# A change to a kernel

A Trainium2 kernel in raw Bass. Each change is traced through the code before it is run; then its result is given, and at the end why.

## The inputs

From the reference program:

~~~python
D_MODEL = 1024
BATCH = 1
SEQ = 256
DEPTH = 2
GRID_W = 64
CTX_LEN = 256
D_MIX = 1024
HEAD_DIM = 64
EPS = 1e-6
A_GROUPS = 4
A_WIDTH = A_GROUPS * HEAD_DIM
CHUNK = 128
B_HEADS = 8
B_KV_HEADS = 2
B_GROUP = B_HEADS // B_KV_HEADS
B_WIDTH = B_HEADS * HEAD_DIM
B_KV_WIDTH = B_KV_HEADS * HEAD_DIM
Q_BLOCK = 128
ATTN_SCALE = HEAD_DIM ** -0.5
ROPE_THETA = 10000.0
HALF_ROT = HEAD_DIM // 2
ROPE_FREQS = HALF_ROT // 2
C_HEADS = 4
C_WIDTH = C_HEADS * HEAD_DIM
M_CHUNK = 128
F_BIAS_LO = 3.0
F_BIAS_HI = 6.0
SPLIT_SIZES = (A_WIDTH, A_WIDTH, A_WIDTH,
               B_WIDTH, B_KV_WIDTH, B_KV_WIDTH, B_WIDTH,
               C_WIDTH, C_WIDTH, C_WIDTH, C_WIDTH, C_WIDTH, 4 * C_HEADS)
D_IN = 3 * A_WIDTH + 2 * B_WIDTH + 2 * B_KV_WIDTH + 5 * C_WIDTH + 4 * C_HEADS
N_MIXERS = 4
N_HEADS = D_MODEL // HEAD_DIM
RMS_EPS = 1e-6
NEG_INF = -1e30
ATTN_QBLOCK = 128
MOBA_BLOCK = 256
MOBA_TOPK = 3
MOBA_QCHUNK = 32
MLA_HEADS = N_HEADS
MLA_Q_LORA = 3 * D_MODEL // 8
def setup_inputs(seed=0):
    out = dict(first_inputs(seed))
    for name, value in second_inputs(seed + 1).items():
        if name != "x":
            out[name + "_2"] = value
    return out
def setup_inputs(seed=0):
    import zlib
    import numpy as np
    out = dict(_drawn_inputs(seed))
    spreads = {}
    factors = {'b_ada': 4.994,
     'g_norm': 6.622,
     'b_s': 8.0,
     'g_q': 8.0,
     'g_k': 8.0,
     'g_head': 8.0,
     'norm_mix_2': 5.507,
     'norm_final_2': 2.846,
     'b_q_norm_2': 8.0,
     'b_kv_norm_2': 8.0,
     'ffn_conv_b_2': 3.706}
    for name, (base, spread) in spreads.items():
        noise = np.random.default_rng([zlib.crc32(name.encode()), seed]).standard_normal(out[name].shape)
        drawn = base * np.exp(spread * noise) if base else spread * noise
        out[name] = jnp.asarray(drawn.astype(out[name].dtype))
    for name, factor in factors.items():
        out[name] = (out[name] * factor).astype(out[name].dtype)
    return out
~~~

## The kernel

This version passes the check below. Parts that the changes do not touch are left out, as marked.

~~~python
from contextlib import ExitStack
import numpy as np
import concourse.bass as bass
from concourse import mybir
F32 = mybir.dt.float32
F32R = mybir.dt.float32r
ALU = mybir.AluOpType
ACT = mybir.ActivationFunctionType
AXX = mybir.AxisListType.X
P = 128
D = 1024
KD = D // P
SEQ, CTX = 256, 256
T = SEQ + CTX
TT = T // P
HD = 64
CHUNK = 2048
EPS = 1e-6
NEG = -1e30
GRID_W = 64
THETA = 10000.0
FF = 2816
NF = FF // 256
# ... lines 24 to 28 left out
    at = 0
# ... lines 30 to 36 left out
CON = {}
def _con_layout():
    at = 0
# ... lines 40 to 47 left out
def shape_constants():
    c = np.zeros((P, NCON), np.float32)
    def put(name, a, rows=slice(0, P)):
        lo, hi = CON[name]
# ... lines 52 to 61 left out
    used = (gate_row | max_row)[:, None]
# ... lines 63 to 84 left out
    inv = (np.float32(THETA) ** (-np.arange(0, 64, 2, dtype=np.float32) / 64)).astype(np.float32)
# ... lines 86 to 88 left out
    inv = (np.float32(THETA) ** (-np.arange(0, 32, 2, dtype=np.float32) / 32)).astype(np.float32)
# ... lines 90 to 112 left out
class Signals:
    def __init__(self, nc, ctx, known):
        self.nc, self.ctx, self.known = nc, ctx, known
        self.sems, self.value, self.reached, self.raiser = {}, {}, {}, {}
        self.seen, self.alias = {}, {}
    def sem(self, kind):
        if kind not in self.sems:
            self.sems[kind] = self.ctx.enter_context(self.nc.semaphore(kind))
            self.value[kind] = 0
        return self.sems[kind]
    def raises(self, key, by=1):
        sem = self.sem(key[0])
        self.value[key[0]] += by
        assert key not in self.reached, key
        self.reached[key] = self.value[key[0]]
        return sem, by
    def when(self, key):
        return self.sem(key[0]), 1 if self.known is None else self.known[key]
    def due(self, eng, *keys):
        points = []
        for key in keys:
# ... lines 134 to 137 left out
            elif key is not None:
                sem, value = self.when(key)
# ... lines 140 to 144 left out
class Use:
    def __init__(self, mem, name, n, fill, free, before):
        self.mem, self.empty = mem, before
        kind = name.rstrip("0123456789")
        self.full = (f"{kind}_filled_by_{fill}", name, n)
        self.read = {who: (f"{kind}_read_by_{who}", name, n) for who in free}
        self.freed = list(self.read.values())
class Buffer:
    def __init__(self, name, mem):
        self.name, self.mem, self.n, self.before = name, mem, 0, []
    def take(self, fill, free):
        u = Use(self.mem, self.name, self.n, fill, free, self.before)
        self.n += 1
        self.before = u.freed
        return u
class Ring:
    def __init__(self, name, mems):
        self.buffers, self.n = [Buffer(f"{name}{i}", m) for i, m in enumerate(mems)], 0
    def take(self, fill, free=("dve",)):
        self.n += 1
        return self.buffers[(self.n - 1) % len(self.buffers)].take(fill, free)
    def last_reads(self):
        return [k for b in self.buffers for k in b.before]
class Stage:
    def __init__(self, name):
        self.name = name
# ... lines 171 to 177 stand in the diff
        kdup_read, gm_mixed = [None], {}
        def sb(name, shape, dt=F32):
            return ctx.enter_context(nc.sbuf_tensor(name, shape, dt))
        X = sb("X", [P, KD, T])
        OPH, OPL = sb("OPH", [P, KD, T], F32R), sb("OPL", [P, KD, T], F32R)
        RAW, SPLIT, TILES = 3, 2, 8
# ... lines 184 to 187 left out
        V = sb("V", [P, NVEC])
        PROJ = sb("PROJ", [P, 21 * T])
# ... lines 190 to 194 left out
        TWIN = [sb(f"TILE{2 * i}", [P, 2, 512]) for i in range(TILES // 2)]
        TILE = [TWIN[i // 2][:, i % 2] for i in range(TILES)]
# ... lines 197 to 199 left out
        BS = sb("BS", [P, 2, 2, P])
        WST = sb("WST", [P, 4, P])
        MOD = sb("MOD", [P, 2, 24, 2])
# ... lines 203 to 206 left out
        EPST = sb("EPST", [P, 1])
        STATE = sb("STATE", [P, 2, 4, 2, HD + 1])
        STAT = sb("STAT", [P, 8, 2, 4])
# ... lines 210 to 236 left out
        FCOL = VA[:].rearrange("p a b c -> p (a b c)")[:, 0:4]
        ident = con_("ident")
# ... lines 239 to 286 left out
        HALF = CHUNK // 2
        def split_hi(act, upto):
            while done["hi"] < min(upto, len(split_list)):
# ... lines 290 to 295 left out
                for h in range(2):
                    part = slice(h * HALF, (h + 1) * HALF)
                    nc.scalar.activation(c.w[0][:, part], c.raw[:, part], ACT.Copy).then_inc(*raises(c.hi[h]))
                done["hi"] += 1
        def split_lo(dve, upto):
            while done["lo"] < min(upto, len(split_list)):
# ... lines 302 to 307 left out
                for h in range(2):
                    part = slice(h * HALF, (h + 1) * HALF)
                    for point in due(dve, c.hi[h]):
                        dve.wait_ge(*point)
                    nc.vector.tensor_tensor(c.w[1][:, part], c.raw[:, part], c.w[0][:, part].bitcast(F32),
                                                 ALU.subtract).then_inc(*raises(c.lo[h]))
                done["lo"] += 1
        def products(out, w, x, start, stop, skip=False):
            nc.tensor.matmul(out, w[0], x[0], start=start, stop=False, skip_group_check=skip)
            nc.tensor.matmul(out, w[0], x[1], start=False, stop=False, skip_group_check=skip)
            return nc.tensor.matmul(out, w[1], x[0], start=False, stop=stop, skip_group_check=skip)
# ... lines 319 to 323 left out
        def stage(name):
            stages.append(Stage(name))
            return stages[-1]
        LN_EXP = "natural_log_exp_and_others"
        class AdaPair:
# ... lines 329 to 334 left out
            def multiply(self, e, n):
# ... lines 336 to 343 left out
                mm.then_inc(*raises(c.used))
# ... lines 345 to 355 left out
            def add_bias(self, e):
# ... lines 357 to 368 left out
                nc.vector.tensor_tensor(made, x, bias, ALU.add).then_inc(*raises(u.read["dve"]))
# ... lines 370 to 542 left out
        def norm(name, src, nk, n, width, ready, gain, shift=None, dst=0, op_free=None, in_place=False,
                 gain_ready=None):
# ... lines 545 to 621 left out
            def act(e):
                act_sum(e)
                if not in_place:
                    act_operand(e)
# ... lines 626 to 663 left out
        def scaled_operand(name, src, nk, gain, ready, op_free, lo, dst=0, summed=None, gain_ready=None):
# ... lines 665 to 704 left out
            def act(self, e, k):
                for point in due(e, self.op_free, self.ready[k]):
                    e.wait_ge(*point)
                nc.scalar.activation(OPH[:, k, 0:self.n], self.blocks[k], ACT.Copy).then_inc(
                    *raises(("y_hi_made", self.name, k)))
            def dve(self, e, k):
                for point in due(e, self.op_free, self.ready[k], ("y_hi_made", self.name, k)):
                    e.wait_ge(*point)
                nc.vector.tensor_tensor(OPL[:, k, 0:self.n], self.blocks[k], OPH[:, k, 0:self.n].bitcast(F32),
                                        ALU.subtract).then_inc(*raises(("y_lo_made", self.name, k)))
# ... lines 715 to 780 left out
            def act(e):
                split_ahead(e, "act", first.s + 2)
                for j in jobs[s.begun:]:
                    empty_bank(e, "act", j)
            def dve(e):
                split_ahead(e, "dve", first.s + 2)
                for j in jobs[s.begun:]:
                    empty_bank(e, "dve", j)
# ... lines 789 to 796 left out
        def cols(c, k, lo, n, width=256):
# ... lines 798 to 808 left out
        def tm_parts(c, lo, n, tts, at=0, first_token=0):
# ... lines 810 to 892 left out
                def act(e):
                    for point in due(e, u.full):
                        e.wait_ge(*point)
                    nc.scalar.activation(VB[:], u.mem[:].rearrange("p (t n) -> p t n", n=P), ACT.Copy).then_inc(
                        *raises(u.read["act"]))
# ... lines 898 to 909 left out
                def dve(e):
                    for point in due(e, u.full, ("gate_b_loaded",)):
                        e.wait_ge(*point)
                    nc.vector.tensor_tensor(GATE[:], u.mem[:, 0:64].rearrange("p (t n) -> p t n", n=16),
                                            GB[:, l, :].unsqueeze(1).broadcast_to([P, TT, 16]),
                                            ALU.add).then_inc(*raises(u.read["dve"]))
# ... lines 916 to 927 left out
        class HeadNorms:
# ... lines 929 to 935 left out
            def square(self, b):
                l, (at, m, g, ready), st = self.l, self.blocks[b], stage(f"qk{self.l}_square")
                t = self.t[b] = small.take("act", ("dve",))
                def act(e):
                    for point in due(e, ready, t.empty):
                        e.wait_ge(*point)
                    nc.scalar.activation(t.mem[:, 0:m], proj(at)[:, 0, 0:m], ACT.Square).then_inc(*raises(t.full))
                st.act = act
            def scale(self, b):
# ... lines 945 to 951 left out
                def act(e):
# ... lines 953 to 955 left out
                    nc.scalar.activation(t.mem[:, 0:m], tot.mem[:, 0:m], ACT.Ln, bias=EPST[:, 0:1],
                                         scale=1.0 / HD).then_inc(*raises(tot.read["act"]))
                    for point in due(e, tot.freed):
                        e.wait_ge(*point)
                    nc.scalar.activation(t.mem[:, 0:m], t.mem[:, 0:m], ACT.Exp, scale=-0.5).then_inc(
                        *raises(("head_factor", l, b)))
                def dve(e):
                    for point in due(e, ("head_factor", l, b)):
                        e.wait_ge(*point)
                    x = proj(at)[:, 0, 0:m]
                    nc.vector.scalar_tensor_tensor(x, x, g, t.mem[:, 0:m], ALU.mult, ALU.mult).then_inc(
                        *raises(("head_scaled", l, b)))
# ... lines 968 to 1000 left out
            def rotate(self, b):
# ... lines 1002 to 1010 left out
                def dve(e):
                    for point in due(e, turned.full):
                        e.wait_ge(*point)
                    nc.vector.tensor_tensor(t.mem[:, 0:SEQ], turned.mem[:, 0:SEQ], con_("sin1"), ALU.mult).then_inc(
                        *raises(turned.read["dve"]))
                    nc.vector.tensor_tensor(x, x, con_("cos1"), ALU.mult).then_inc(*tick("dve"))
                    for point in due(e, turned.freed):
                        e.wait_ge(*point)
# ... lines 1019 to 1024 stand in the diff
                self.name, self.parts, self.v, self.ready, self.v_ready = name, parts, v, ready, v_ready
                self.turned_by, self.masked_by, self.lo = turned_by, masked_by, lo
                self.S, self.E, self.T, self.O, self.full = {}, {}, {}, {}, {}
                self.twin = twin[1]
            def take_step(self, n):
                what, p = n
                if what == "score":
                    self.S[p] = [b.take("pe", ("act",)) for b in banks[2:4]]
                    self.E[p] = [b.take("act", ("pe",)) for b in tile.buffers[2 * (p % 4):2 * (p % 4) + 2]]
# ... lines 1034 to 1041 left out
            def block(self, k):
                return self.O[k].freed
            def pe_step(self, e, n):
                what, p = n
                if what == "score":
# ... lines 1047 to 1049 left out
                    for i, heads in enumerate(pairs_):
                        for b in range(2):
                            at, n = (0, P) if b == 0 else (P, SEQ)
                            for r, (q, k) in enumerate(heads):
                                mm = nc.tensor.matmul(self.S[p][r].mem[:, at:at + n], q[:, b * P:(b + 1) * P], k[:, 0:n],
                                                      start=i == 0 and b == 0,
                                                      stop=i == len(pairs_) - 1 and self.masked_by == "dve",
                                                      skip_group_check=True)
                                if i == len(pairs_) - 1 and b and self.masked_by == "dve":
                                    mm.then_inc(*raises(self.S[p][r].full))
                    if self.masked_by == "pe":
                        for point in due(e, ("mask_blocks_set",)):
                            e.wait_ge(*point)
                        for r in range(2):
                            own = self.S[p][r].mem.rearrange("p (a b) -> p a b", b=2 * P)[:, :, 0:P]
                            nc.tensor.matmul(own, MASK[0], MASK[1].unsqueeze(1).broadcast_to([P, 2, P]), start=False,
                                             stop=True, skip_group_check=True).then_inc(*raises(self.S[p][r].full))
# ... lines 1067 to 1074 left out
                if what == "weigh":
                    for point in due(e, self.full[p], self.O[p].empty, self.v_ready(p)):
                        e.wait_ge(*point)
                    for at, n, kb in ((0, SEQ, 0), (SEQ, P, 1)):
                        for r in range(2):
                            rows = slice(64 * r, 64 * r + 64)
                            mm = nc.tensor.matmul(self.O[p].mem[rows, SEQ - n:SEQ], self.v(kb, 2 * p + r),
                                                  self.E[p][r].mem[:, at:at + n], start=kb == 0, stop=kb == 1,
                                                  skip_group_check=True)
# ... lines 1084 to 1086 left out
            def dve_step(self, e, what, p):
# ... lines 1088 to 1098 left out
                if what == "norm":
                    for point in due(e, self.S[p][1].read["act"]):
                        e.wait_ge(*point)
                    nc.vector.reciprocal(STAT[:, p, 1, 0:4], STAT[:, p, 1, 0:4]).then_inc(
# ... lines 1103 to 1105 left out
                if what == "out":
# ... lines 1107 to 1109 left out
                    nc.vector.tensor_tensor(OPL[:, p, self.lo:self.lo + SEQ], o.mem[:, 0:SEQ],
                                            OPH[:, p, self.lo:self.lo + SEQ].bitcast(F32), ALU.subtract).then_inc(
                        *raises(o.read["dve"]))
            def act_step(self, e, what, p):
                if what == "exp":
                    for b, (at, n) in enumerate(((0, P), (P, SEQ))):
                        for r in range(2):
# ... lines 1117 to 1119 left out
                            nc.scalar.activation(self.E[p][r].mem[:, at:at + n], self.S[p][r].mem[:, at:at + n], ACT.Exp,
                                                 bias=STAT[:, p, 0, i:i + 1], accum_out=STAT[:, p, 1, i:i + 1]).then_inc(
# ... lines 1122 to 1124 left out
                if what == "out":
# ... lines 1126 to 1128 left out
                    nc.scalar.activation(OPH[:, p, self.lo:self.lo + SEQ], o.mem[:, 0:SEQ], ACT.Copy).then_inc(
# ... lines 1130 to 1135 left out
            def pool_step(self, e, n):
                what, p = n
                if what == "norm":
                    for point in due(e, ("sum_inverted", self.name, p)):
                        e.wait_ge(*point)
                    for r in range(2):
                        for b, (at, n) in enumerate(((0, P), (P, SEQ))):
                            x, i = self.E[p][r].mem[:, at:at + n], 2 * b + r
                            nc.gpsimd.tensor_tensor(x, x, STAT[:, p, 1, i:i + 1].broadcast_to([P, n]), ALU.mult).then_inc(
                                *raises(("p_normed", self.name, p, r) if b else ("p_part_normed", self.name, p, r)))
        class HeadPairs:
# ... lines 1147 to 1168 left out
            def scores(self, e, j):
# ... lines 1170 to 1172 left out
                for r, h, rows in self.heads(j):
                    nc.tensor.matmul(self.S[j][r].mem[:, 0:nkb * P], proj(QB + p)[rows, 0, c0:c0 + P],
                                     KDUP[rows, h // 4, kb0 * P:(kb0 + nkb) * P], start=True,
                                     stop=True).then_inc(*raises(self.S[j][r].full))
# ... lines 1177 to 1213 left out
            def exps(self, e, j):
                n = self.blocks[j][3] * P
                if j >= 8:
                    e.wait_ge(*when(("p_normed", self.name, j - 8, 1)))
                for r in range(2):
                    for point in due(e, self.E[j][r].empty, ("neg_max", self.name, j, r)):
                        e.wait_ge(*point)
                    nc.scalar.activation(self.E[j][r].mem[:, 0:n], self.S[j][r].mem[:, 0:n], ACT.Exp,
                                         bias=STAT[:, j % 8, 0, r:r + 1],
                                         accum_out=STAT[:, j % 8, 1, r:r + 1]).then_inc(
                        *raises(self.S[j][r].read["act"]))
            def invert(self, e, j):
                for point in due(e, self.S[j][1].read["act"]):
                    e.wait_ge(*point)
                nc.vector.reciprocal(STAT[:, j % 8, 1, 0:2], STAT[:, j % 8, 1, 0:2]).then_inc(
# ... lines 1229 to 1317 left out
                def act(e):
                    e.wait_ge(*when(("v_centred", l)))
                    for i in range(self.nh):
                        for point in due(e, self.sq[i].empty):
                            e.wait_ge(*point)
                        nc.scalar.activation(self.sq[i].mem[:].rearrange("p (t g d) -> p t g d", t=2, d=HD),
                                             AV[:, 2 * i:2 * i + 2], ACT.Square).then_inc(*raises(self.sq[i].full))
                def dve(e):
                    for i in range(self.nh):
                        for point in due(e, self.sq[i].full):
                            e.wait_ge(*point)
                        nc.vector.tensor_reduce(self.var[:, 8 * i:8 * i + 8],
                                                self.sq[i].mem[:].rearrange("p (g d) -> p g d", d=HD), AXX,
                                                ALU.add).then_inc(*raises(self.sq[i].read["dve"]))
# ... lines 1332 to 1334 left out
                def act(e):
                    nc.scalar.preload_act_table_set(LN_EXP)
                    for point in due(e, self.sq[-1].freed, ("eps_set",)):
                        e.wait_ge(*point)
                    nc.scalar.activation(self.var, self.var, ACT.Ln, bias=EPST[:, 0:1], scale=1.0 / HD).then_inc(
                        *raises(("v_log", l)))
                    e.wait_ge(*when(("v_log", l)))
                    nc.scalar.activation(self.var, self.var, ACT.Exp, scale=-0.5).then_inc(*raises(("v_rstd", l)))
                def dve(e):
                    e.wait_ge(*when(("v_rstd", l)))
                    nc.vector.tensor_tensor(self.groups, self.groups, spread(self.var, ng, HD), ALU.mult).then_inc(
                        *raises(("v_normed", l)))
# ... lines 1347 to 1404 left out
                def act(e):
                    nc.scalar.preload_act_table_set(LN_EXP)
                    e.wait_ge(*when(("forget_abs", l)))
                    nc.scalar.activation(LF[:, 1], LF[:, 0], ACT.Exp).then_inc(*raises(("forget_exp", l)))
                    e.wait_ge(*when(("forget_exp", l)))
                    e.wait_ge(*when(("ones_set",)))
                    nc.scalar.activation(LF[:, 2], LF[:, 1], ACT.Ln, bias=ONES[:, 0:1]).then_inc(
                        *raises(("forget_log", l)))
# ... lines 1413 to 1426 left out
                def act(e):
                    for j in range(2):
                        for point in due(e, kb[j].full, ("keys_weighed", l - 1, 2) if l else None):
                            e.wait_ge(*point)
                        nc.scalar.activation(KTM[:, :, 2 * j:2 * j + 2, :],
                                             kb[j].mem[:].rearrange("p (t h d) -> p t h d", t=TT, d=HD), ACT.Copy,
                                             scale=HD ** -0.5).then_inc(*raises(kb[j].read["act"]))
# ... lines 1434 to 1535 left out
                def act(e):
                    nc.scalar.preload_act_table_set(LN_EXP)
                    e.wait_ge(*when(("decay_args", l)))
                    nc.scalar.activation(DW[:], DW[:], ACT.Exp).then_inc(*raises(("decays", l)))
# ... lines 1540 to 1574 left out
                def dve(e):
                    for point in due(e, nb.full):
                        e.wait_ge(*point)
                    x = nb.mem[:, 0:32].rearrange("p (d c) -> p d c", d=2)
                    nc.vector.tensor_tensor(two(IG[:, 1]), x, two(CUM[:, 0]), ALU.subtract).then_inc(*tick("dve"))
                    nc.vector.tensor_tensor(two(IG[:, 0]), x, self.before, ALU.add).then_inc(*raises(nb.read["dve"]))
                def act(e):
                    nc.scalar.preload_act_table_set(LN_EXP)
                    for point in due(e, nb.freed):
                        e.wait_ge(*point)
                    nc.scalar.activation(IG[:], IG[:], ACT.Exp).then_inc(*raises(("inter_weights", l)))
# ... lines 1586 to 1669 left out
                def dve(e):
                    for d, mask in ((0, "up"), (1, "low")):
                        for point in due(e, u.D[d].full, u.e[d].empty, ("constants_loaded",)):
                            e.wait_ge(*point)
                        nc.vector.tensor_tensor(u.e[d].mem[:].rearrange("p (h t) -> p h t", t=P),
                                                u.D[d].mem[:].rearrange("p (h t) -> p h t", t=P),
                                                con_(mask).unsqueeze(1).broadcast_to([P, 4, P]), ALU.add).then_inc(
                            *raises(u.D[d].read["dve"]))
                def act(e):
                    nc.scalar.preload_act_table_set(LN_EXP)
                    for d in range(2):
                        for point in due(e, u.D[d].freed):
                            e.wait_ge(*point)
                        nc.scalar.activation(u.e[d].mem[:], u.e[d].mem[:], ACT.Exp).then_inc(
                            *raises(("chunk_weights", l, tt, d)))
# ... lines 1685 to 1759 left out
        class RecurrentOut:
# ... lines 1761 to 1770 left out
                def act(e):
                    for point in due(e, self.last):
                        e.wait_ge(*point)
                    for j in range(2):
                        for point in due(e, self.sq[j].empty):
                            e.wait_ge(*point)
                        nc.scalar.activation(self.sq[j].mem[:, 0:n], self.h[j], ACT.Square).then_inc(
                            *raises(self.sq[j].full))
                def dve(e):
                    for j in range(2):
                        for point in due(e, self.sq[j].full):
                            e.wait_ge(*point)
                        nc.vector.tensor_reduce(self.r[:, ng * j:ng * (j + 1)],
                                                self.sq[j].mem[:, 0:n].rearrange("p (g d) -> p g d", d=HD), AXX,
                                                ALU.add).then_inc(*raises(self.sq[j].read["dve"]))
                st.act, st.dve = act, dve
            def scale(self):
# ... lines 1788 to 1796 left out
                def dve(e):
                    e.wait_ge(*when(("h_rstd", l)))
                    for j in range(2):
                        x = self.h[j].rearrange("p (g d) -> p g d", d=HD)
                        nc.vector.tensor_tensor(x, x, spread(self.r[:, ng * j:ng * (j + 1)], ng, HD),
                                                ALU.mult).then_inc(*raises(("h_normed", l, j)))
# ... lines 1803 to 1818 left out
                def dve(e):
                    for j in range(2):
                        for point in due(e, self.bank[j].full, ("c_gates", l, j)):
                            e.wait_ge(*point)
                        z = proj(CZ + j)[:, 0, 0:n]
                        nc.vector.scalar_tensor_tensor(z, self.bank[j].mem[:, 0:n], vec("g_head", 2 * l + j), z,
                                                       ALU.mult, ALU.mult).then_inc(*raises(self.bank[j].read["dve"]))
# ... lines 1826 to 1902 left out
            def act(e):
                first.split_first(e, "act")
                for what, n in plan:
                    what.step(e, "act", n)
            def dve(e):
                first.split_first(e, "dve")
                for what, n in plan:
                    what.step(e, "dve", n)
# ... lines 1911 to 1915 left out
        def moba_qkv(op_block, columns_ready, lo):
# ... lines 1917 to 1919 left out
            for name, c in zip(QKV_ORDER, take(QKV)):
                i = 4 * "qkv".index(name[0]) + int(name[1])
                if i < 8:
                    who = "act"
                    scale = HD ** -0.5 if i < 4 else 1.0
                    jobs += fm_jobs(c, SEQ, who, lambda e, u, t, v, i=i, who=who, scale=scale: copy_out(who, view[:, 2 * i:2 * i + 2, :], v, scale=scale).then_inc(*raises(u.read[who])), lo)
                else:
                    def evict_v(e, u, i=i):
                        for point in due(e, columns_ready):
                            e.wait_ge(*point)
                        for t in range(2):
                            nc.scalar.activation(values[:, t, (i - 8) * 256:(i - 7) * 256],
                                                 u.mem[:, 256 * t:256 * (t + 1)], ACT.Copy,
                                                 scale=FCOL[:, t:t + 1]).then_inc(*raises(u.read["act"] if t else ("moba_v_half_copied", i)))
# ... lines 1934 to 1941 left out
        def rotate(name, n_groups, group, nb, lhsT, cos, sin, ready, tables_ready=None):
# ... lines 1943 to 1985 left out
        def ffn(l, ready, op_free, lo, hidden):
            total = SquareSum(f"ffn{l}", x_block, KD)
            operand = scaled_operand(f"ffn{l}", x_block, KD, lambda k: vec("norm_ffn", KD * l + k), ready, op_free,
                                     lo, summed=total)
            op_block = operand.block
            r = factor(0)
            HH = [OPH[:, 2 * i:2 * i + 2, hidden:hidden + SEQ] for i in range(2)]
            HL = [OPL[:, 2 * i:2 * i + 2, hidden:hidden + SEQ] for i in range(2)]
# ... lines 1994 to 1997 left out
            acc = [b.take("pe", ("dve",)) for b in banks[4:8]]
# ... lines 1999 to 2011 left out
            def wide(e, u, ch):
                for point in due(e, u.empty, ch.lo):
                    e.wait_ge(*point)
                for t in range(2):
                    if t == 1 and ch is first:
                        total.add(e, range(6, KD))
                    for k in range(KD):
                        for point in due(e, op_block(k)):
                            e.wait_ge(*point)
                        mm = products(u.mem[:, t * SEQ:(t + 1) * SEQ], cols(ch, k, t * P, P), op(k, lo, SEQ), k == 0,
                                      k == KD - 1)
                mm.then_inc(*raises(u.full))
            def narrow(e, c, ch):
                for point in due(e, ch.lo, ("h_hi_made", l, c), ("h_lo_made", l, c)):
                    e.wait_ge(*point)
                if c == 0:
                    for point in due(e, [a.empty for a in acc]):
                        e.wait_ge(*point)
                for f in range(KD):
                    for t in range(2):
                        mm = products(acc[f // 2].mem[:, (f % 2) * SEQ:(f % 2 + 1) * SEQ],
# ... lines 2033 to 2038 stand in the diff
                for what, c, ch in order:
                    if what == "gate":
# ... lines 2041 to 2048 stand in the diff
                split_hi(e, first.s + 2)
                inverse_root(e, f"ffn{l}", r, total.tot.mem[:, 0:SEQ], 1.0 / D, total.full, total.tot.read["act"])
                for c in range(NF):
# ... lines 2052 to 2055 left out
                    for b in range(2):
                        nc.scalar.activation(t1[c].mem[:, b * SEQ:(b + 1) * SEQ],
                                                  pad[c % 2][:, b, 2:SEQ + 2], ACT.Identity,
                                                  bias=vec("conv_b", 22 * l + j + b),
                                                  scale=vec("conv_w", 66 * l + 44 + j + b)).then_inc(*raises(("newest_tap", l, c) if b else ("tap_made", l, c)))
                    split_hi(e, by["up", c].s + 3)
                    e.wait_ge(*when(("conv_done", l, c)))
                    nc.scalar.activation(t1[c].mem[:], t1[c].mem[:], ACT.Gelu).then_inc(*raises(("gelu_made", l, c)))
                    for point in due(e, t2[c].full):
                        e.wait_ge(*point)
                    if c >= 2:
# ... lines 2067 to 2072 stand in the diff
                    nc.vector.memset(pad[i][:, :, 0:2], 0.0).then_inc(*raises(("pads_zeroed", l, i)))
                split_lo(e, first.s + 2)
                for c in range(NF):
                    j = 2 * c
# ... lines 2077 to 2085 left out
                    for tap in (1, 0):
# ... lines 2087 to 2095 left out
                        if tap:
                            e.wait_ge(*when(("older_tap", l, c, 1)))
# ... lines 2098 to 2103 left out
                    nc.vector.tensor_tensor(t2[c].mem[:], t1[c].mem[:], t2[c].mem[:], ALU.mult).then_inc(*raises(t2[c].full))
                    e.wait_ge(*when(("h_hi_made", l, c)))
                    if c >= 2:
                        e.wait_ge(*when(("down_added", l, c - 2)))
# ... lines 2108 to 2115 stand in the diff
                g[c].freed[:] = [("gate_scaled", l, c)]
# ... lines 2117 to 2122 stand in the diff
            return s
        def lat(i):
            m = (AV if i < 4 else KTM)[:].rearrange("p a b c -> p (a b c)")
            return m[:, (i % 4) * SEQ:(i % 4 + 1) * SEQ]
        def mla_latent(op_block, lo):
            jobs = []
            for i, c in zip((2, 1, 0), take(LAT)):
# ... lines 2130 to 2133 left out
                jobs += fm_jobs(c, SEQ, "act", evict, lo)
# ... lines 2135 to 2173 left out
        def mla_v(columns_ready):
            c, = take(1)
            jobs = []
            for half in range(2):
                for tt in range(2):
                    parts = [(c, lambda m: m[:], 2, lambda k, tt=tt, half=half: (
                        op(3 + k, tt * P, P), cols(c, k, 512 * half, 512, 1024)))]
                    def evict_v(e, u, tt=tt, half=half):
                        for point in due(e, columns_ready):
                            e.wait_ge(*point)
                        nc.scalar.activation(V3[:, tt, 512 * half:512 * half + 512], u.mem[:], ACT.Copy,
                                             scale=FCOL[:, 2 + tt:3 + tt]).then_inc(*raises(u.read["act"]))
# ... lines 2186 to 2197 left out
            def dve(e):
                for point in due(e, bank.full, t.empty):
                    e.wait_ge(*point)
                nc.vector.tensor_tensor(t.mem[:, 0:SEQ], bank.mem[:, 0:SEQ], con_("sinm"), ALU.mult).then_inc(
                    *raises(bank.read["dve"]))
# ... lines 2203 to 2217 left out
        for i, at in enumerate(((None, area[0]), (area[1], area[2]), (area[3], area[4]), (None, None))):
            scale = take(1, False, at=at[0])
# ... lines 2220 to 2224 left out
        for l in range(2):
# ... lines 2226 to 2361 left out
            sp = SplitOperand(f"y{l}", [proj(b)[:, 0, 0:m] for b in
# ... lines 2363 to 2401 left out
        def plain_norm(name, gains, k0, ready, op_free, in_place=False):
            return norm(name, x_block, KD, SEQ, D, ready, lambda v, k: vec(gains, k0 + k), op_free=op_free,
                        in_place=in_place)
        low, high = 0, SEQ
        class Extra:
# ... lines 2407 to 2414 left out
                todo = self.acts if who == "act" else self.dves
                if n in todo:
                    todo[n](e)
# ... lines 2418 to 2428 stand in the diff
                operand.dve(e)
                split_lo(e, operand.ahead)
                rest_dve(e)
            s.act, s.dve, s.pe = act, dve, lambda e: total.add(e, range(6))
        sum1 = SquareSum("first_final", x_block, KD)
# ... lines 2434 to 2437 left out
        def first_final_act(e):
            for i, name in enumerate(("ident", "low")):
                nc.scalar.activation(MASK[i], con_(name), ACT.Copy).then_inc(
                    *raises(("mask_blocks_set",) if i else ("mask_ident_set",)))
            inverse_root(e, "first_final", factor(0), sum1.tot.mem[:, 0:SEQ], 1.0 / D, sum1.full, sum1.tot.read["act"])
# ... lines 2443 to 2461 left out
        def mix0_dve(e):
# ... lines 2463 to 2465 left out
            e.wait_ge(*when(("mix0_factor",)))
# ... lines 2467 to 2474 left out
        at = CausalPairs("moba", [lambda p, r: (qkv.qk[rows(r), p, :], qkv.qk[rows(r), 8 + p, :])],
                         lambda b, h: qkv.v[:, b, h * HD:(h + 1) * HD],
                         lambda p: [rt.ready[p // 2], rt.ready[4 + p // 2]], lambda p: qkv.v_ready[p // 2],
                         "act", "dve", low)
# ... lines 2479 to 2485 left out
        W = lambda i, ks: [(beside, (i, ks))]
# ... lines 2487 to 2500 left out
        ff = ffn(0, wo.block, qkv.used, high, low)
# ... lines 2502 to 2524 left out
            def act(e):
                for total, operand, ks in which:
                    for k in ks:
                        for point in due(e, operand.ready(k)):
                            e.wait_ge(*point)
                        total.square(e, k)
                    operand.act(e, ks)
            def dve(e):
                for total, operand, ks in which:
                    operand.dve(e, ks)
            return act, dve
        def latent_dve(total, out):
            def dve(e):
                for point in due(e, total.full, sumx.tot.read["dve"]):
                    e.wait_ge(*point)
                width = KV_LORA if total is sumkv else Q_LORA
                nc.vector.scalar_tensor_tensor(out, total.tot.mem[:, 0:SEQ], 1.0 / width, factor(1), ALU.mult,
                                               ALU.add).then_inc(*raises(total.tot.read["dve"]))
# ... lines 2543 to 2562 left out
        kind = {"K": mk, "Q": mq, "V": mv}
# ... lines 2564 to 2569 left out
        given = {n: mq[i].u.freed for job, i in job_of.items() for n in job}
# ... lines 2571 to 2574 left out
        at = CausalPairs("mla", [lambda p, r: (QN[rows(r), block_of[f"n{p}"], :], KN[rows(r), p, :]),
                                 lambda p, r: (QN[few_rows(p, r), block_of[f"r{p // 2}"], :], lat(5)[few_rows(p, r)])],
                         lambda b, h: V3[:, b, h * HD:(h + 1) * HD],
                         lambda p: [given[f"n{p}"], rq.ready[p // 2], mk[p // 2].u.freed, ("shared_key_given",)],
                         lambda p: [mv[2 * (p // 4) + t].u.freed for t in range(2)], "dve", "pe", high)
# ... lines 2580 to 2582 left out
        full = lambda what, i: [(what, ("fill", i)), (what, ("act", i)), (what, ("dve", i))]
# ... lines 2584 to 2590 left out
        W = lambda i, ks: [(beside, (i, ks))]
# ... lines 2592 to 2600 left out
                sc(7), mx(7), ex(7), tu(5), tk(5), W(1, range(0, 2)), n_(7), we(4), ou(4), W(0, range(3, 4)),
                tu(6), tk(6), W(1, range(2, 4)), we(5), ou(5), W(0, range(4, 5)), tu(7), tk(7), W(1, range(4, 5)),
                we(6), ou(6), W(0, range(5, 6)), we(7), ou(7), W(1, range(5, 6)), W(0, range(6, 8)), W(0, None),
                W(1, range(6, 8)), W(1, None)]
# ... lines 2605 to 2611 stand in the diff
        def _(sp):
            sp.dma_start(V[:], vecs).then_inc(*raises(("vecs_loaded",), 16))
            lo_, hi_ = CON["ident"][0], CON["cond_rows"][1]
            for j in range(KD // 2):
                sp.dma_start(X[:, 2 * j:2 * j + 2, :], x_in[:, 2 * j:2 * j + 2, :]).then_inc(
                    *raises((f"x{j}_loaded", 0), 16))
            sp.dma_start(C[:, lo_:hi_], con[:, lo_:hi_]).then_inc(*raises(("ident_loaded",), 16))
            for c in chunks:
                if c.before is not None:
                    for point in due(sp, c.before.lo if c.before.split else c.before.used):
                        sp.wait_ge(*point)
                sp.dma_start(c.raw[:], stream[c.i]).then_inc(*raises(c.loaded, 16))
                if c.i == 9:
                    sp.dma_start(GWF, gate_w).then_inc(*raises(("gate_w_loaded",), 16))
                    sp.dma_start(GB[:], gate_b).then_inc(*raises(("gate_b_loaded",), 16))
                if c.i == 10:
                    sp.dma_start(C[:, hi_:], con[:, hi_:]).then_inc(*raises(("constants_loaded",), 16))
                if c.i == 11:
                    sp.dma_start(WST[:], w_s[0]).then_inc(*raises(("w_s_loaded", 0), 16))
                    sp.dma_start(BS[:], b_s).then_inc(*raises(("b_s_loaded",), 16))
                if c.i == 2 * ADA + IN + OUT + IN - 1:
# ... lines 2633 to 2642 stand in the diff
                if s.pe:
                    s.pe(pe)
        @block.scalar
# ... lines 2646 to 2649 left out
        @block.vector
# ... lines 2651 to 2654 left out
        @block.gpsimd
        def _(pool):
            for s in stages:
                if s.pool:
                    s.pool(pool)
    return sg.reached
# ... lines 2661 to 2670 stand in the diff
    def fm(v):
        return v.reshape(-1, P).T
    def blocks(w, cols):
        k, n = w.shape
        c = w.reshape(k // P, P, n // cols, cols).transpose(2, 1, 0, 3)
        return c.reshape(n // cols, P, -1)
# ... lines 2677 to 2694 left out
    def ffn_chunks(l):
        part = {"gate": blocks(a["ffn_w_gate_2"][l], 256), "up": blocks(a["ffn_w_up_2"][l], 256),
                "down": a["ffn_w_down_2"][l].reshape(NF, 2, P, D).transpose(0, 2, 1, 3).reshape(NF, P, -1)}
        return np.stack([part[what][c] for what, c in ffn_order()])
# ... lines 2699 to 2712 left out
    pieces = {
        "b_ada": fm(a["b_ada"].reshape(-1)), "g_norm": fm(a["g_norm"].reshape(-1)), "g_final": fm(a["g_final"]),
        "norm_mix": fm(a["norm_mix_2"].reshape(-1)), "norm_ffn": fm(a["norm_ffn_2"].reshape(-1)),
        "norm_final": fm(a["norm_final_2"]), "q_norm": fm(a["b_q_norm_2"][0]), "kv_norm": fm(a["b_kv_norm_2"][0]),
        "g_head": fm(a["g_head"].reshape(-1)), "conv_b": fm(a["ffn_conv_b_2"].reshape(-1)),
        "conv_w": fm(a["ffn_conv_w_2"].reshape(-1)),
        "cond": np.concatenate([fm(a["c"].reshape(-1)), fm(a["c_ctx"])], 1),
# ... lines 2720 to 2722 left out
    b_s = a["b_s"].reshape(2, 2, 2, 1, P)
    return {
        "stream": np.concatenate(s),
        "vecs": np.concatenate([pieces[n] for n in VEC], 1),
        "con": shape_constants(),
        "x_in": x.T.reshape(KD, P, T).transpose(1, 0, 2),
        "gate_w": a["w_in"][:, :, IN * 256:].reshape(2, KD, P, 16).transpose(2, 0, 1, 3),
# ... lines 2730 to 2735 stand in the diff
    from concourse.bass_utils import run_bass_kernel_spmd
    known = _program_into(bacc.Bacc("TRN2", target_bir_lowering=False, num_devices=1), None)
    nc = bacc.Bacc("TRN2", target_bir_lowering=False, num_devices=1)
# ... lines 2739 to 2742 stand in the diff
~~~

## The check

Each version is built for the chip and then run in the instruction-level simulator with its race detector on. The run must end, and the outputs must be finite and agree with the reference within bounds. A version can fail by a data race, a semaphore race, a deadlock, NaN or inf, wrong values, a read of memory that it has not written, or a refusal by the build. The simulator fills memory that was never written with NaN and refuses most reads of bytes that still belong to an earlier tile. The race detector takes semaphore waits and drains, with what follows from them, as order. Queue order serves between TensorE's matmuls and transposes, except in the row-tile case below; on another engine it does not order a compute instruction's write after an earlier compute instruction's read, whatever the distance. It also counts as data races, when nothing orders them, two engines on one PSUM bank and 32-partition quadrant, reads included; two matmuls from different row tiles of one tiling mode into one bank and quadrant; and two Pool instructions in which different Q7 cores both read or both write the same 16 partitions, the cores being counted from each operand's start partition. A wait on an engine's compute instruction covers its earlier compute instructions. Most reads of SBUF or PSUM bytes last written under another tensor's name are refused, padding included.

## Change 1, to the kernel above

~~~diff
--- before.py
+++ after.py
@@ -171,7 +171,7 @@
         self.pe = self.act = self.dve = self.pool = None
 class Piece:
     pass
-def program(nc, known, stream, vecs, con, x_in, gate_w, gate_b, b_s, w_s, out):
+def program(nc, known, stream, vecs, con, x_in, gate_w, gate_b, b_s, w_s, last_gain, out):
     with ExitStack() as ctx:
         sg = Signals(nc, ctx, known)
         raises, when, due, alias = sg.raises, sg.when, sg.due, sg.alias
@@ -1019,6 +1019,7 @@
                     e.wait_ge(*ticked("dve"))
                     nc.vector.tensor_tensor(x, x, t.mem[:, 0:SEQ], ALU.add).then_inc(*raises(t.read["dve"]))
                 st.pe, st.dve = pe, dve
+        GAIN_ROW, ROWS = PROJ[:, 0:D], [PROJ[:, D + 512 * i:D + 512 * (i + 1)] for i in range(4)]
         MASK = [GWH[:, i].rearrange("p k n -> p (k n)") for i in range(2)]
         class CausalPairs:
             def __init__(self, name, parts, v, ready, v_ready, turned_by, masked_by, lo):
@@ -2033,6 +2034,27 @@
                                       tuple(w[:, t * D + f * P:t * D + (f + 1) * P] for w in ch.w),
                                       (HH[c % 2][:, t, :], HL[c % 2][:, t, :]),
                                       c == 0 and t == 0 and f % 2 == 0, c == NF - 1 and t == 1, skip=True)
+                    if c == NF - 1 and f in (1, 3, 5):
+                        mm.then_inc(*raises(("sum_given", l, f // 2)))
+                mm.then_inc(*raises(ch.used))
+            def by_token(e, c, ch):
+                if c == 0:
+                    for point in due(e, [a.empty for a in acc]):
+                        e.wait_ge(*point)
+                    for i, a in enumerate(acc):
+                        for k in range(4):
+                            nc.tensor.matmul(a.mem[:, k * P:(k + 1) * P], X[:, 4 * (i % 2) + k, P * (i // 2):P * (i // 2) + P],
+                                             ident, start=k == 0, stop=False, skip_group_check=True)
+                for point in due(e, ch.lo, ("h_hi_made", l, c), ("h_lo_made", l, c)):
+                    e.wait_ge(*point)
+                for i, a in enumerate(acc):
+                    for t in range(2):
+                        at, tokens = t * D + 512 * (i % 2), slice(P * (i // 2), P * (i // 2) + P)
+                        w = tuple(w[:, at:at + 512] for w in ch.w)
+                        mm = products(a.mem[:], (HH[c % 2][:, t, tokens], HL[c % 2][:, t, tokens]), w, False,
+                                      c == NF - 1 and t == 1, skip=True)
+                    if c == NF - 1 and i < 3:
+                        mm.then_inc(*raises(("sum_given", l, i)))
                 mm.then_inc(*raises(ch.used))
             def pe(e):
                 total.add(e, range(6))
@@ -2041,8 +2063,10 @@
                         wide(e, g[c], ch)
                     elif what == "up":
                         wide(e, up[c], ch)
+                    elif l == 0:
+                        narrow(e, c, ch)
                     else:
-                        narrow(e, c, ch)
+                        by_token(e, c, ch)
             def act(e):
                 operand.act(e)
                 nc.scalar.preload_act_table_set(LN_EXP)
@@ -2067,6 +2091,7 @@
                         e.wait_ge(*when(("down_added", l, c - 2)))
                     nc.scalar.activation(HH[c % 2], two(t2[c].mem), ACT.Copy).then_inc(*raises(("h_hi_made", l, c)))
                     split_hi(e, by["up", c].s + 4)
+                nc.scalar.preload_act_table_set(LN_EXP)
             def dve(e):
                 operand.dve(e)
                 for i in range(2):
@@ -2108,8 +2133,9 @@
                     nc.vector.tensor_tensor(HL[c % 2], two(t2[c].mem), HH[c % 2].bitcast(F32),
                                                  ALU.subtract).then_inc(*raises(("h_lo_made", l, c)))
                     split_lo(e, by["up", c].s + 4)
-                e.wait_ge(*when(("down_added", l, NF - 1)))
-                for i, a in enumerate(acc):
+                for i, a in enumerate(acc if l == 0 else ()):
+                    for point in due(e, given[i]):
+                        e.wait_ge(*point)
                     x = X[:, 2 * i:2 * i + 2, 0:SEQ]
                     nc.vector.tensor_tensor(x, two(a.mem), x, ALU.add).then_inc(*raises(a.read["dve"]))
             for c in range(NF):
@@ -2117,6 +2143,8 @@
                 t1[c].freed[:] = [t2[c].full]
                 t2[c].freed[:] = [("h_lo_made", l, c)]
             s.pe, s.act, s.dve = pe, act, dve
+            given = [("sum_given", l, i) for i in range(3)] + [("down_added", l, NF - 1)]
+            s.acc, s.given = acc, given
             s.block = lambda k: acc[k // 2].freed
             s.used = [("down_added", l, NF - 1)]
             s.operand_used = [up[NF - 1].full]
@@ -2418,11 +2446,47 @@
             def pool_step(self, e, n):
                 if n in self.pools:
                     self.pools[n](e)
+        def row_norm(ff):
+            s = stage("last_norm")
+            part, bias, inv = (STAT[:, i, 0, 0:4] for i in range(3))
+            def act(e):
+                for point in due(e, ("eps_set",)):
+                    e.wait_ge(*point)
+                for i, a in enumerate(ff.acc):
+                    for point in due(e, ff.given[i], tile.buffers[i].before):
+                        e.wait_ge(*point)
+                    nc.scalar.activation(TILE[i], a.mem[:], ACT.Square, accum_out=part[:, i:i + 1]).then_inc(
+                        *raises(("row_squares", i)))
+                    if i % 2:
+                        t = i // 2
+                        for point in due(e, ("row_bias", t), ("row_squares", i)):
+                            e.wait_ge(*point)
+                        nc.scalar.activation(inv[:, t:t + 1], part[:, i:i + 1], ACT.Ln, bias=bias[:, t:t + 1],
+                                             scale=1.0 / D).then_inc(*raises(("row_log", t)))
+                        e.wait_ge(*when(("row_log", t)))
+                        nc.scalar.activation(inv[:, t:t + 1], inv[:, t:t + 1], ACT.Exp, scale=-0.5).then_inc(
+                            *raises(("row_factor", t)))
+            def dve(e):
+                for t in range(2):
+                    e.wait_ge(*when(("row_squares", 2 * t)))
+                    nc.vector.tensor_scalar(bias[:, t:t + 1], part[:, 2 * t:2 * t + 1], 1.0 / D, EPS, ALU.mult,
+                                            ALU.add).then_inc(*raises(("row_bias", t)))
+                    for point in due(e, ("row_factor", t), ("last_gain_loaded",)):
+                        e.wait_ge(*point)
+                    for i in (2 * t, 2 * t + 1):
+                        for point in due(e, ("row_squares", i)):
+                            e.wait_ge(*point)
+                        nc.vector.scalar_tensor_tensor(ROWS[i], ff.acc[i].mem[:], inv[:, t:t + 1],
+                                                       GAIN_ROW[:, 512 * (i % 2):512 * (i % 2) + 512], ALU.mult,
+                                                       ALU.mult).then_inc(*raises(("rows_normed", i)))
+            s.act, s.dve = act, dve
+            return s
         def normalised_stage(name, operand, total, rest_act, rest_dve):
             s = stage(name)
             def act(e):
+                if name == "first_final":
+                    nc.scalar.preload_act_table_set(LN_EXP)
                 operand.act(e)
-                nc.scalar.preload_act_table_set(LN_EXP)
                 split_hi(e, operand.ahead)
                 rest_act(e)
             def dve(e):
@@ -2605,7 +2669,7 @@
         plan = [item for items in plan for item in items]
         in_turn(mla, plan, la)
         ff = ffn(1, wo.block, mj.used, low, high)
-        last = plain_norm("last_norm", "norm_final", 0, ff.block, None, in_place=True)
+        last = row_norm(ff)
         assert len(chunks) == N_CHUNKS, len(chunks)
         block = ctx.enter_context(nc.Block())
         @block.sync
@@ -2633,10 +2697,15 @@
                     for point in due(sp, gm_mixed[0]):
                         sp.wait_ge(*point)
                     sp.dma_start(WST[:], w_s[1]).then_inc(*raises(("w_s_loaded", 1), 16))
-            for point in due(sp, last.ready):
+            for point in due(sp, [at.S[7][r].full for r in range(2)]):
                 sp.wait_ge(*point)
-            sp.dma_start(out, X[:, :, 0:SEQ]).then_inc(*raises(("out_stored", 0), 16))
-            sp.wait_ge(*when(("out_stored", 0)))
+            sp.dma_start(GAIN_ROW, last_gain).then_inc(*raises(("last_gain_loaded",), 16))
+            for i in range(4):
+                sp.wait_ge(*when(("rows_normed", i)))
+                sp.dma_start(out[i // 2, :, 512 * (i % 2):512 * (i % 2) + 512], ROWS[i]).then_inc(
+                    *raises((f"out{i}_stored", 0), 16))
+            for i in range(4):
+                sp.wait_ge(*when((f"out{i}_stored", 0)))
         @block.tensor
         def _(pe):
             for s in stages:
@@ -2661,10 +2730,11 @@
 _SHAPES = {
     "stream": (N_CHUNKS, P, CHUNK), "vecs": (P, NVEC), "con": (P, NCON), "x_in": (P, KD, T),
     "gate_w": (P, 2, KD, 16), "gate_b": (P, 2, 16), "b_s": (P, 2, 2, P), "w_s": (2, P, 4, P),
+    "last_gain": (P, D),
 }
 def _program_into(nc, known):
     args = [nc.dram_tensor(f"in_{n}", s, F32, kind="ExternalInput").ap() for n, s in _SHAPES.items()]
-    out = nc.dram_tensor("out_0", (P, KD, SEQ), F32, kind="ExternalOutput").ap()
+    out = nc.dram_tensor("out_0", (SEQ // P, P, D), F32, kind="ExternalOutput").ap()
     return program(nc, known, *args, out)
 def lay_out(i):
     a = {k: np.asarray(v) for k, v in i.items()}
@@ -2730,6 +2800,7 @@
         "gate_b": np.broadcast_to(a["b_gates"][None], (P, 2, 16)),
         "b_s": np.broadcast_to(b_s, (2, 2, 2, HD, P)).reshape(2, 2, P, P).transpose(2, 0, 1, 3),
         "w_s": a["w_s"].transpose(0, 3, 1, 2),
+        "last_gain": np.broadcast_to(a["norm_final_2"], (P, D)),
     }
 def kernel(**inputs):
     import concourse.bacc as bacc
@@ -2739,4 +2810,4 @@
     _program_into(nc, known)
     arrays = {f"in_{n}": np.ascontiguousarray(v) for n, v in lay_out(inputs).items()}
     r = run_bass_kernel_spmd(nc, [arrays], core_ids=[0])
-    return r.results[0]["out_0"].transpose(2, 1, 0).reshape(1, SEQ, D)
+    return r.results[0]["out_0"].reshape(1, SEQ, D)
~~~

### Trace

1. The diff, in order.
   - `program` gains `last_gain`.
   - `GAIN_ROW` is PROJ columns 0:1024. `ROWS` are four 512-column pieces, 1024:3072. PROJ has 21*512 = 10752 columns.
   - `narrow` raises `sum_given` at c = 10, f = 1, 3, 5. The new `by_token` works on `acc` (banks 4:8), X, `ident`, HH, HL and `ch.w`.
   - `pe` takes `narrow` for l = 0 and `by_token` for l = 1.
   - LN_EXP is preloaded at the end of the ffn ACT code.
   - The ffn DVE tail runs only for l = 0 and waits per bank. `s.acc` and `s.given` are set.
   - `row_norm` is new: STAT rows 0 to 2, TILE 0 to 3, ROWS, and semaphores `row_squares`, `row_bias`, `row_log`, `row_factor`, `rows_normed`.
   - `normalised_stage` preloads only for `first_final`.
   - `last` becomes `row_norm(ff)`. Sync loads the gain and stores four pieces.
   - Shapes, host gain and host reshape follow.

2. Layout of `by_token`. The seed is `matmul(a.mem[:, k*P:(k+1)*P], X[:, 4*(i%2)+k, P*(i//2):...], ident)`, which is X.T @ I: tokens on partitions, features in columns. For i = 0, k = 0 it gives features 0:128 of tokens 0:128. For i = 1, k = 3 it gives block 7, features 896:1024. For i = 2 the tokens are 128:256. Here lo = `low` = 0, and the residual is X[:, :, 0:SEQ]. The down product uses stationary HH[c%2][:, t, tokens] (128 by 128) and moving `w[:, t*D+512*(i%2)]`, 512 wide. At t = 1, i = 3 that is 1536:2048, the end of a 2048 chunk. The host `down` layout is [P, 2, D], so t picks the hidden half and the columns are natural features. `products` gives hi*hi, hi*lo and lo*hi with swapped roles, the same three terms. Layout closes.

3. Accumulate bits. Does `start=k == 0` on only the first 128 columns leave the other columns adding onto stale data? The Trainium skill's PSUM page says a `first_mm` matmul clears the bits of the whole 2 KiB bank over the written quadrants, and a later write overwrites where the bit is clear. The output covers 128 partitions, so all four quadrants clear. k = 1, 2, 3 overwrite their own columns, then every product with start False adds. Each bank gets its own k = 0 start, and no start follows in it. The seed goes through the PE, not through an engine write. Closed. An output of 512 fp32 is exactly one bank.

4. Who wrote X and `ident` before the PE reads them? `wide(e, g[0])` precedes c = 0 of `by_token` and waits `op_block(k)` for all eight k; those operands are made from X blocks after `ready`. The l = 1 DVE loop is over `()`, so nothing rewrites X afterwards. For `ident`, the PE waited `("mask_blocks_set",)` in the mla scores, raised by ACT after copying `con_("ident")`, which puts the load before it. Banks: `due(e, [a.empty for a in acc])` now stands before the seeds, hence before the first write. The H waits stand before the products. Both operands of the seed are F32, both in SBUF, output in PSUM: legal.

5. `sum_given` counts. l = 0 raises 1, 2, 3 after f = 1, 3, 5; l = 1 raises 4, 5, 6 after i = 0, 1, 2. All are PE increments. The last matmul carries only `ch.used`, so no instruction carries both. In l = 0, DVE reads bank i when f = 2i+1, t = 1 is done; the PE is then in bank i+1 or later, so no shared bank. Bank 3 waits `down_added` for NF-1. The line joining `ch.used` to `down_added` is left out, but the old tail relied on the same key. Later reuse of the hidden half (HH, HL) is guarded by `s.used`, still `down_added`. `given` is assigned after `def dve`, but before the body is emitted, and is local to `ffn`, so the later mla dictionary `given` is separate.

6. `row_norm` by hand. ACT: i = 0 waits given[0], squares bank 4, `row_squares` = 1. i = 1 squares, value 2, then waits `row_bias` 1. DVE: waits `row_squares` 1, writes bias = sq0/D + EPS, `row_bias` = 1. ACT: Ln(sq1/D + bias), `row_log` = 1, waits it, Exp with -0.5, `row_factor` = 1. DVE: waits factor and gain, then row_squares 1 and 2, writes ROWS 0 and 1. t = 1 uses values 3, 4, 2, 2, 2. ACT at i = 3 needs `row_bias` 2, which needs `row_squares` 3, already raised, and the gain load. No cycle. The result is rsqrt(mean + EPS), as wanted.

7. Bank collisions in `row_norm`. While DVE reads banks 4 and 5, ACT reads 6 and 7; DVE waits `row_squares` i before reading bank i. ACT squares bank i only after `given[i]`, when the PE is past it. `scalar_tensor_tensor` has one PSUM tensor, one SBUF tensor, one SBUF scalar: legal. ACT's table: Ln and Exp are in LN_EXP, and the ScalarE page says loads are placed before every activation that needs one, so the moved preloads cannot change values.

8. STAT and TILE reuse. STAT[:, 0..2, 0] held mla negative maxima, read by ACT as `bias`. ACT's new `accum_out` write needs more than queue order; it waits `given[0]`, raised by a PE matmul after `("h_hi_made", l, c)`, an ACT increment later than all exps. DVE's bias write follows `row_squares`. DVE reads `part[:, 0]` and `part[:, 2]` behind the `row_squares` waits; ACT's other writes to `part[:, i]` are in other columns. TILE[i] waits `tile.buffers[i].before`, read at emission, with in-place `t1[c].freed[:]` and `t2[c].freed[:]`: `t2.full` covers DVE's read of t1, `h_lo_made` covers DVE's read of t2 and, through `h_hi_made`, ACT's. Closed.

9. PROJ under the gain load. Could `sp.dma_start(GAIN_ROW, last_gain)` overwrite live mla operands? It waits `at.S[7][r].full`, the last scores. V3 is read later by `weigh` for pairs 4 to 7, so if V3 lay there this wait would not be enough. But the load stands after the chunk loop. The last down chunk waits for `c.before.lo`, a chunk deep in ffn 1, whose split by DVE follows ffn operands made from X after the attention output. All attention reads are therefore behind it by waits. ffn's `pad` placement is in omitted lines; a pad inside PROJ 0:1024 would be overwritten, and nothing printed places it there.

10. ROWS writes follow `row_squares`, hence the PE's final groups for that bank; old readers of PROJ lie behind. Stores: `rows_normed` i = 1..4 from DVE, each store with its own semaphore, all four awaited at 16. `at` at the sync block is the mla CausalPairs by the printed assignments; S is filled by `take_step`, separate from the engine emission, though its caller is left out.

11. Output. `out[i // 2, :, 512*(i%2):...]` with shape (2, 128, 1024) reshapes to (1, 256, 1024) in token order. The gain `norm_final_2` is broadcast over partitions and natural in features, matching `ROWS`. Semaphore kinds grow by about eleven less those of the old norm; the total cannot be formed.

12. Weighing. No fault was found in the printed lines. The riskiest new access is the gain DMA into PROJ 0:1024 during ffn 1. It is closed against attention by the chunk loop's `c.before.lo` waits together with the S[7] wait, and stays open only for placements in omitted lines. The seed over stale bank bits closes at `start=k == 0`. The forecast is a pass.

Verdict before the run: it passes the check (chance of passing: 80 in 100).

### Result

The version passed the check.

## Why change 1 passed

A near version failed with a semaphore race:

~~~text
SemaphoreRace: SP (I-499) waits for semaphore $124 out_stored >= 16, which can be met by SP (I-490) (incremented it to 16) and also by SP (I-496) (incremented it to 64): on hardware the wait may pass after either.
~~~

From that version to this one:

~~~diff
--- before.py
+++ after.py
@@ -2704,7 +2704,7 @@
                 sp.wait_ge(*when(("rows_normed", i)))
                 sp.dma_start(out[i // 2, :, 512 * (i % 2):512 * (i % 2) + 512], ROWS[i]).then_inc(
-                    *raises(("out_stored", i), 16))
+                    *raises((f"out{i}_stored", 0), 16))
             for i in range(4):
-                sp.wait_ge(*when(("out_stored", i)))
+                sp.wait_ge(*when((f"out{i}_stored", 0)))
         @block.tensor
         def _(pe):
~~~

The four output stores are issued back to back from sync. Each waits only for its own `rows_normed` value, so several can be in flight together. The place most easily broken is how their completion is counted.

`Signals.raises` takes the semaphore from `key[0]`. With `f"out{i}_stored"` as `key[0]`, each store gets its own semaphore, is the only one to raise it, by 16, and is awaited at 16.

The near version wrote `("out_stored", i)`. There `key[0]` was the same for all i, so the stores shared one semaphore with targets 16, 32, 48 and 64. The message says that I-499's wait for 16 can be met by I-490, which took it to 16, and also by I-496, which took it to 64. These are likely the first and last stores.

The deciding rule lies behind the message: an increment that a wait did not count must be ordered after the wait or after the increments that the wait counted, and here the later stores' increments are ordered after neither. The Trainium skill's DMA page gives the reason: a DMA's 16 is made of increments from engines that finish independently, so with two DMAs in flight on one semaphore the later one's can fill the earlier one's count. It asks for one semaphore per in-flight slot.

The kernel before the change had a single output store, so its `("out_stored", 0)` had one raiser and one wait.

On a chip. No chip run of this version is shown, and a pass in the simulator leaves that open.

The trace in hindsight. The forecast was right. Step 10 decided it: "each store with its own semaphore, all four awaited at 16", which is what separates this version from the near one. It did not say why a shared semaphore would fail, and step 12 ranked the gain load as the riskiest access instead. Step 5 rested on left-out lines for the link from `ch.used` to `down_added`, step 9 for the placement of `pad`, and step 10 for the caller of `take_step`. The pass settles, for the simulator, that the gain load into PROJ 0:1024 meets no live data and that the semaphore total is accepted by the build.

To carry over. When one output DMA is split into several that may be in flight together, check that each gets its own semaphore, or that every wait on a shared one counts all of them. In a helper that picks the semaphore by `key[0]`, a changed index in the rest of the key does not separate them.
